# Attention phase: placement of the output-evacuation stages (O_AT) within the five-block step of the scalar and vector engines

A Trainium2 kernel in raw Bass, reviewed for correctness before it was run.

## The reference

~~~python
import functools
import jax, jax.numpy as jnp
from jax import lax
import numpy as np
D_MODEL = 1024
BATCH = 1
SEQ = 1024
DEPTH = 2
GRID_W = 64
CTX_LEN = 256
N_MIXERS = 4
NORM_EPS = 1e-6
FNET_GROUPS = 4
ATTN_HEAD_DIM = 64
ATTN_Q_HEADS = D_MODEL // ATTN_HEAD_DIM
ATTN_KV_HEADS = 2
ATTN_GROUP = ATTN_Q_HEADS // ATTN_KV_HEADS
WINDOW = 128
ATTN_BLOCK = 128
ROPE_THETA = 10000.0
ROPE_PAIRS = ATTN_HEAD_DIM // 4
CONV_WIDTH = 31
GMLP_CHUNK = 128
GMLP_GROUPS = 4
GMLP_HALF = D_MODEL
D_FF = 4 * D_MODEL
kernel_name = 'hybrid_fourier_swa_conv_gmlp_prefix_dit'
def _rms_norm(x, g):
    xf = x.astype(jnp.float32)
    y = xf * lax.rsqrt(jnp.mean(jnp.square(xf), axis=-1, keepdims=True) + NORM_EPS)
    return (y * g.astype(jnp.float32)).astype(x.dtype)
def _layer_norm(x, g, b):
    xf = x.astype(jnp.float32)
    mu = jnp.mean(xf, axis=-1, keepdims=True)
    var = jnp.mean(jnp.square(xf - mu), axis=-1, keepdims=True)
    y = (xf - mu) * lax.rsqrt(var + NORM_EPS)
    return (y * g.astype(jnp.float32) + b.astype(jnp.float32)).astype(x.dtype)
def _modulate(h, shift, scale):
    return h * (1.0 + scale) + shift
def _axial_rope_tables(rows):
    row = jnp.repeat(jnp.arange(rows, dtype=jnp.float32), GRID_W)
    col = jnp.tile(jnp.arange(GRID_W, dtype=jnp.float32), rows)
    inv = ROPE_THETA ** (-jnp.arange(ROPE_PAIRS, dtype=jnp.float32) / ROPE_PAIRS)
    ang_r = row[:, None] * inv[None, :]
    ang_c = col[:, None] * inv[None, :]
    return (jnp.cos(ang_r), jnp.sin(ang_r), jnp.cos(ang_c), jnp.sin(ang_c))
def _rotate(x, cos, sin):
    x1, x2 = x[..., :ROPE_PAIRS], x[..., ROPE_PAIRS:]
    cos = cos[None, :, None, :]
    sin = sin[None, :, None, :]
    return jnp.concatenate([x1 * cos - x2 * sin, x2 * cos + x1 * sin], axis=-1)
def _apply_axial_rope(x, tabs):
    cr, sr, cc, sc = tabs
    xf = x.astype(jnp.float32)
    half = ATTN_HEAD_DIM // 2
    out = jnp.concatenate([_rotate(xf[..., :half], cr, sr), _rotate(xf[..., half:], cc, sc)], axis=-1)
    return out.astype(x.dtype)
def _fourier_mixer(h, w_out, b_out):
    b, s, _ = h.shape
    hf = h.astype(jnp.float32).reshape(b, s, FNET_GROUPS, D_MODEL // FNET_GROUPS)
    mixed = jnp.fft.fft2(hf, axes=(1, 3), norm='ortho').real
    mixed = mixed.reshape(b, s, D_MODEL).astype(h.dtype)
    return mixed @ w_out + b_out
def _attn_qkv(h, w_qkv, q_g, k_g):
    b, s, _ = h.shape
    nq = ATTN_Q_HEADS * ATTN_HEAD_DIM
    nk = ATTN_KV_HEADS * ATTN_HEAD_DIM
    qkv = h @ w_qkv
    q = _rms_norm(qkv[..., :nq].reshape(b, s, ATTN_Q_HEADS, ATTN_HEAD_DIM), q_g)
    k = _rms_norm(qkv[..., nq:nq + nk].reshape(b, s, ATTN_KV_HEADS, ATTN_HEAD_DIM), k_g)
    v = qkv[..., nq + nk:].reshape(b, s, ATTN_KV_HEADS, ATTN_HEAD_DIM)
    return q, k, v
def _sink_softmax(scores, sink_kg):
    s_sink = jnp.broadcast_to(sink_kg[:, :, None, None], scores.shape[:-1] + (1,))
    p = jax.nn.softmax(jnp.concatenate([scores, s_sink], axis=-1), axis=-1)
    return p[..., :-1]
def _banded_attention(q, k, v, k_ctx, v_ctx, sink_kg):
    b, seq_len = q.shape[0], q.shape[1]
    nb = seq_len // ATTN_BLOCK
    scale = ATTN_HEAD_DIM ** -0.5
    n_band = 3 * ATTN_BLOCK
    qb = q.reshape(b, nb, ATTN_BLOCK, ATTN_KV_HEADS, ATTN_GROUP, ATTN_HEAD_DIM).transpose(1, 0, 2, 3, 4, 5)
    def band(t):
        tb = t.reshape(b, nb, ATTN_BLOCK, ATTN_KV_HEADS, ATTN_HEAD_DIM)
        tp = jnp.pad(tb, ((0, 0), (1, 1), (0, 0), (0, 0), (0, 0)))
        return jnp.concatenate([tp[:, :-2], tp[:, 1:-1], tp[:, 2:]], axis=2).transpose(1, 0, 2, 3, 4)
    kb, vb = band(k), band(v)
    def one_block(args):
        qj, kj, vj, j = args
        qpos = j * ATTN_BLOCK + jnp.arange(ATTN_BLOCK)
        kpos = (j - 1) * ATTN_BLOCK + jnp.arange(n_band)
        valid = (jnp.abs(qpos[:, None] - kpos[None, :]) <= WINDOW) & (kpos >= 0)[None, :] & (kpos < seq_len)[None, :]
        s_win = jnp.einsum('bqkgd,bskd->bkgqs', qj, kj).astype(jnp.float32) * scale
        s_win = jnp.where(valid, s_win, -jnp.inf)
        s_ctx = jnp.einsum('bqkgd,blkd->bkgql', qj, k_ctx).astype(jnp.float32) * scale
        p = _sink_softmax(jnp.concatenate([s_win, s_ctx], axis=-1), sink_kg)
        p_win = p[..., :n_band].astype(vj.dtype)
        p_ctx = p[..., n_band:].astype(v_ctx.dtype)
        return jnp.einsum('bkgqs,bskd->bqkgd', p_win, vj) + jnp.einsum('bkgql,blkd->bqkgd', p_ctx, v_ctx)
    out = lax.map(one_block, (qb, kb, vb, jnp.arange(nb)))
    return out.transpose(1, 0, 2, 3, 4, 5).reshape(b, seq_len, ATTN_Q_HEADS * ATTN_HEAD_DIM)
def _context_attention(qc, kc, vc, sink_kg):
    b, l = qc.shape[0], qc.shape[1]
    scale = ATTN_HEAD_DIM ** -0.5
    qg = qc.reshape(b, l, ATTN_KV_HEADS, ATTN_GROUP, ATTN_HEAD_DIM)
    sc = jnp.einsum('blkgd,bmkd->bkglm', qg, kc).astype(jnp.float32) * scale
    p = _sink_softmax(sc, sink_kg).astype(vc.dtype)
    return jnp.einsum('bkglm,bmkd->blkgd', p, vc).reshape(b, l, ATTN_Q_HEADS * ATTN_HEAD_DIM)
def _window_gqa_mixer(h_lat, h_ctx, rope, w_qkv, q_g, k_g, sink, w_o, with_ctx_out):
    q, k, v = _attn_qkv(h_lat, w_qkv, q_g, k_g)
    q = _apply_axial_rope(q, rope)
    k = _apply_axial_rope(k, rope)
    qc, kc, vc = _attn_qkv(h_ctx, w_qkv, q_g, k_g)
    sink_kg = sink.astype(jnp.float32).reshape(ATTN_KV_HEADS, ATTN_GROUP)
    y_lat = _banded_attention(q, k, v, kc, vc, sink_kg) @ w_o
    y_ctx = _context_attention(qc, kc, vc, sink_kg) @ w_o if with_ctx_out else None
    return y_lat, y_ctx
def _conv_module(h, w_in, b_in, dw, dw_b, ln_g, ln_b, w_out, b_out):
    a = h @ w_in + b_in
    u = a[..., :D_MODEL] * jax.nn.sigmoid(a[..., D_MODEL:])
    u = lax.conv_general_dilated(u, dw[:, None, :].astype(u.dtype), window_strides=(1,),
                                 padding=[(CONV_WIDTH // 2, CONV_WIDTH // 2)],
                                 dimension_numbers=('NWC', 'WIO', 'NWC'),
                                 feature_group_count=D_MODEL) + dw_b
    u = jax.nn.silu(_layer_norm(u, ln_g, ln_b))
    return u @ w_out + b_out
def _chunk_gmlp(h, w_in, b_in, ln_g, ln_b, w_s, b_s, w_out):
    b, s, _ = h.shape
    z = jax.nn.gelu(h @ w_in + b_in)
    u, v = z[..., :GMLP_HALF], z[..., GMLP_HALF:]
    v = _layer_norm(v, ln_g, ln_b)
    nc = s // GMLP_CHUNK
    vc = v.reshape(b, nc, GMLP_CHUNK, GMLP_GROUPS, GMLP_HALF // GMLP_GROUPS)
    sg = jnp.einsum('gpq,bnqgd->bnpgd', w_s, vc) + b_s.T[None, None, :, :, None]
    return (u * sg.reshape(b, s, GMLP_HALF)) @ w_out
def _sq_relu_mlp(h, w1, w2):
    return jnp.square(jax.nn.relu(h @ w1)) @ w2
def setup_inputs(seed: int = 0) -> dict:
    key = jax.random.key(seed)
    ks = iter(jax.random.split(key, 40))
    def nrm(shape, s):
        return jax.random.normal(next(ks), shape, jnp.float32) * s
    n_a, n_b, n_c, n_d = (len(range(m, DEPTH, N_MIXERS)) for m in range(N_MIXERS))
    D = D_MODEL
    qkv_w = (ATTN_Q_HEADS + 2 * ATTN_KV_HEADS) * ATTN_HEAD_DIM
    gd = GMLP_HALF // GMLP_GROUPS
    return {
        'x': nrm((BATCH, SEQ, D), 1.0),
        'c': nrm((BATCH, D), 1.0),
        'ctx': nrm((BATCH, CTX_LEN, D), 1.0),
        'c_ctx': nrm((D,), 1.0),
        'ada_w': nrm((DEPTH, D, 6 * D), 0.5 * D ** -0.5),
        'ada_b': nrm((DEPTH, 6 * D), 0.02),
        'norm1_g': 1.0 + nrm((DEPTH, D), 0.05),
        'norm2_g': 1.0 + nrm((DEPTH, D), 0.05),
        'mlp_w1': nrm((DEPTH, D, D_FF), D ** -0.5),
        'mlp_w2': nrm((DEPTH, D_FF, D), D_FF ** -0.5),
        'fnet_w': nrm((n_a, D, D), D ** -0.5),
        'fnet_b': nrm((n_a, D), 0.02),
        'attn_w_qkv': nrm((n_b, D, qkv_w), D ** -0.5),
        'attn_q_g': 1.0 + nrm((n_b, ATTN_HEAD_DIM), 0.05),
        'attn_k_g': 1.0 + nrm((n_b, ATTN_HEAD_DIM), 0.05),
        'attn_sink': nrm((n_b, ATTN_Q_HEADS), 0.5),
        'attn_w_o': nrm((n_b, D, D), D ** -0.5),
        'conv_w_in': nrm((n_c, D, 2 * D), D ** -0.5),
        'conv_b_in': nrm((n_c, 2 * D), 0.02),
        'conv_dw': nrm((n_c, CONV_WIDTH, D), CONV_WIDTH ** -0.5),
        'conv_dw_b': nrm((n_c, D), 0.02),
        'conv_ln_g': 1.0 + nrm((n_c, D), 0.05),
        'conv_ln_b': nrm((n_c, D), 0.02),
        'conv_w_out': nrm((n_c, D, D), D ** -0.5),
        'conv_b_out': nrm((n_c, D), 0.02),
        'gmlp_w_in': nrm((n_d, D, 2 * GMLP_HALF), D ** -0.5),
        'gmlp_b_in': nrm((n_d, 2 * GMLP_HALF), 0.02),
        'gmlp_ln_g': 1.0 + nrm((n_d, GMLP_HALF), 0.05),
        'gmlp_ln_b': nrm((n_d, GMLP_HALF), 0.02),
        'gmlp_w_s': nrm((n_d, GMLP_GROUPS, GMLP_CHUNK, GMLP_CHUNK), 0.5 * GMLP_CHUNK ** -0.5),
        'gmlp_b_s': 1.0 + nrm((n_d, GMLP_GROUPS, GMLP_CHUNK), 0.1),
        'gmlp_w_out': nrm((n_d, GMLP_HALF, D), GMLP_HALF ** -0.5),
    }
def reference(x, c, ctx, c_ctx, ada_w, ada_b, norm1_g, norm2_g, mlp_w1, mlp_w2,
              fnet_w, fnet_b, attn_w_qkv, attn_q_g, attn_k_g, attn_sink, attn_w_o,
              conv_w_in, conv_b_in, conv_dw, conv_dw_b, conv_ln_g, conv_ln_b, conv_w_out, conv_b_out,
              gmlp_w_in, gmlp_b_in, gmlp_ln_g, gmlp_ln_b, gmlp_w_s, gmlp_b_s, gmlp_w_out):
    ROWS = x.shape[1] // GRID_W
    rope = _axial_rope_tables(ROWS)
    silu_c = jax.nn.silu(c)
    silu_cc = jax.nn.silu(c_ctx)
    h_lat, h_ctx = x, ctx
    for i in range(DEPTH):
        last = i == DEPTH - 1
        kind, li = i % N_MIXERS, i // N_MIXERS
        sh1, sc1, g1, sh2, sc2, g2 = jnp.split((silu_c @ ada_w[i] + ada_b[i])[:, None, :], 6, axis=-1)
        csh1, csc1, cg1, csh2, csc2, cg2 = jnp.split(silu_cc @ ada_w[i] + ada_b[i], 6, axis=-1)
        need_ctx_in = (not last) or kind == 1
        n_lat = _modulate(_rms_norm(h_lat, norm1_g[i]), sh1, sc1)
        n_ctx = _modulate(_rms_norm(h_ctx, norm1_g[i]), csh1, csc1) if need_ctx_in else None
        if kind == 1:
            y_lat, y_ctx = _window_gqa_mixer(n_lat, n_ctx, rope, attn_w_qkv[li], attn_q_g[li], attn_k_g[li],
                                             attn_sink[li], attn_w_o[li], not last)
        else:
            if kind == 0:
                mix = functools.partial(_fourier_mixer, w_out=fnet_w[li], b_out=fnet_b[li])
            elif kind == 2:
                mix = functools.partial(_conv_module, w_in=conv_w_in[li], b_in=conv_b_in[li], dw=conv_dw[li],
                                        dw_b=conv_dw_b[li], ln_g=conv_ln_g[li], ln_b=conv_ln_b[li],
                                        w_out=conv_w_out[li], b_out=conv_b_out[li])
            else:
                mix = functools.partial(_chunk_gmlp, w_in=gmlp_w_in[li], b_in=gmlp_b_in[li], ln_g=gmlp_ln_g[li],
                                        ln_b=gmlp_ln_b[li], w_s=gmlp_w_s[li], b_s=gmlp_b_s[li],
                                        w_out=gmlp_w_out[li])
            y_lat = mix(n_lat)
            y_ctx = mix(n_ctx) if not last else None
        h_lat = h_lat + g1 * y_lat
        h_lat = h_lat + g2 * _sq_relu_mlp(_modulate(_rms_norm(h_lat, norm2_g[i]), sh2, sc2), mlp_w1[i], mlp_w2[i])
        if not last:
            h_ctx = h_ctx + cg1 * y_ctx
            h_ctx = h_ctx + cg2 * _sq_relu_mlp(_modulate(_rms_norm(h_ctx, norm2_g[i]), csh2, csc2),
                                               mlp_w1[i], mlp_w2[i])
    return h_lat
_drawn_inputs = setup_inputs
def setup_inputs(seed=0):
    import zlib
    import numpy as np
    out = dict(_drawn_inputs(seed))
    spreads = {}
    factors = {'ctx': 3.854,
     'norm1_g': 4.644,
     'fnet_b': 8.0,
     'attn_q_g': 8.0,
     'attn_k_g': 8.0,
     'attn_sink': 8.0}
    for name, (base, spread) in spreads.items():
        noise = np.random.default_rng([zlib.crc32(name.encode()), seed]).standard_normal(out[name].shape)
        drawn = base * np.exp(spread * noise) if base else spread * noise
        out[name] = __import__('jax').numpy.asarray(drawn.astype(out[name].dtype))
    for name, factor in factors.items():
        out[name] = (out[name] * factor).astype(out[name].dtype)
    return out
~~~

## The kernel before

This version passed the check below.

Parts that the change does not touch are left out, as marked.

~~~python
import numpy as np
import concourse.bass as bass
from concourse import mybir
from contextlib import ExitStack
F32 = mybir.dt.float32
F32R = mybir.dt.float32r
ALU = mybir.AluOpType
ACT = mybir.ActivationFunctionType
AX = mybir.AxisListType
P = 128
D = 1024
KC = D // P
LAT, CTX = 1024, 256
T = LAT + CTX
NT = T // P
DEPTH = 2
DFF = 4 * D
EPS = 1e-6
HD = 64
HEADS, KVH = 16, 2
QB = LAT // P
KEYS = 3 * P + CTX
GW = 256
BIG = 1e30
PRE = 64
BLOCKS = [(0, 512), (512, 512), (1024, 256)]
V_N1, V_N2, V_ADAB, V_FB, V_C = 0, 16, 32, 128, 136
V_ALL = 152
PIECE = 512
# ... lines 30 to 39 left out
def hybrid_kernel(nc, x, ctxt, vecs, ada0, ada1, w1, w2, fnet_w, wqkv, wo, qkg, sink, dft, rope, masks, eye, out, park, qd):
    ctx = ExitStack()
    with ctx:
        held = ExitStack()
        numbers = []
        def sem(name):
            s = held.enter_context(nc.semaphore(name))
# ... lines 47 to 55 left out
        def sb(name, shape, dt=F32, where=ctx):
            return where.enter_context(nc.sbuf_tensor(name, shape, dt))
        def banks(name, n, where):
            return [where.enter_context(nc.psum_tensor(f"{name}{i}", [P, 512], F32)) for i in range(n)]
# ... lines 60 to 72 left out
        RING = 4
        PIECES = 6 * D // PIECE
        M = PIECE // P
# ... lines 76 to 190 left out
def fnet_mix(nc, sem, sb, banks, x, ctxt, dft, rstd_tm, mod, nh, nl):
    GR = D // GW
    SETS = [([(0, 0)], 0, 0, 0), ([(1, 2)], 0, 256, 0), ([(2, 4), (3, 6)], 1, 0, 0), ([(0, 8)], 1, 256, 1)]
    FIXED = {0: 0, 3: 1}
    with ExitStack() as ph:
# ... lines 196 to 218 left out
        with nc.Block() as block:
# ... lines 220 to 329 left out
            def _(pe):
                pe.wait_ge(s_tl, 4)
                with pe.Fori(0, GR) as g:
# ... lines 333 to 342 left out
                    TERMS = [(cs, kt) for cs in range(2) for kt in range(2)]
# ... lines 344 to 362 left out
def fnet_out(nc, sem, sb, banks, x, ctxt, fnet_w, ada1, vec, svec, ones, mod, g1b, ident, nh, nl, ht):
    UNITS, SLOTS, UW = 6, 3, 4 * PIECE
    M = PIECE // P
    STEPS = [(u, kk, c) for u in range(UNITS) for kk in range(4 if u < 2 else 2) for c in range(2)]
    NS = len(STEPS)
    STEPS_TO = [sum(1 for s in STEPS if s[0] <= u) for u in range(UNITS)]
    with ExitStack() as ph:
# ... lines 370 to 375 left out
        XS = SLOTS * UW // D
# ... lines 377 to 528 left out
def mlp(nc, sem, sb, banks, layer, nblocks, w1, w2, mod, meanw, eps, nh, nl, ht):
    PAIRS = DFF // (2 * P)
    TB = BLOCKS[:nblocks]
    NB = nblocks
    N = f"l{layer}_"
# ... lines 534 to 670 left out
def norm_out(nc, sem, sb, banks, layer, park, mod, meanw, eps, nh, nl, ht):
    with ExitStack() as ph:
# ... lines 673 to 678 left out
        UN = [(b, t0, n, k) for b, (t0, n) in enumerate(BLOCKS) for k in range(KC)]
# ... lines 680 to 705 left out
                    act.activation(nh[:, k, t0:t0 + n], tn[u % 2][:, 0:n], ACT.Copy).then_inc(s_nh, 1)
            @block.vector
            def _(dve):
                def low(u):
                    _, t0, n, k = UN[u]
                    dve.wait_ge(s_nh, u + 1)
                    lo_part(dve, nl[:, k, t0:t0 + n], tn[u % 2][:, 0:n], nh[:, k, t0:t0 + n]).then_inc(s_nl, 1)
                for u, (b, t0, n, k) in enumerate(UN):
                    if k == 0:
                        dve.wait_ge(s_std, b + 1)
                        dve.reciprocal(rb[b % 2][:, 0:n], rb[b % 2][:, 0:n]).then_inc(s_rb, 1)
                        dve.wait_ge(s_rb, b + 1)
                    if u >= 2:
                        dve.wait_ge(s_nl, u - 1)
                    dve.tensor_tensor(tn[u % 2][:, 0:n], ht[:, k, t0:t0 + n], rb[b % 2][:, 0:n], ALU.mult).then_inc(s_t, 1)
                    if u >= 1:
                        low(u - 1)
                low(len(UN) - 1)
            @block.tensor
            def _(pe):
                for u, (b, t0, n, k) in enumerate(UN):
                    pe.wait_ge(s_sq, u + 1)
                    pe.matmul(ms_ps[b][:, 0:n], meanw[:], sq[k % 2][:, 0:n], start=(k == 0), stop=(k == KC - 1)).then_inc(s_ms, 1)
def qkv(nc, sem, sb, banks, wqkv, qkg, rope, ident, eps, nh, nl, qd, kh, kl, vs):
    KV0 = D
    COLS = [(KV0, 2 * KVH * HD), (0, 512), (512, 512)]
    UNITS = [(0, t) for t in range(NT)] + [(c, t) for c in (1, 2) for t in range(QB)]
    HB = 8
    first = {c: min(u for u, (cc, _) in enumerate(UNITS) if cc == c) for c in range(3)}
    with ExitStack() as ph:
        wf = sb("qwf", [P, KC // 2, 512], where=ph)
        wh = sb("qwh", [P, KC, 512], F32R, where=ph)
        wl = sb("qwl", [P, KC, 512], F32R, where=ph)
        g = sb("qkg_sb", [P, 2, HD], where=ph)
        ct = sb("ct", [P, 2, NT, HD], where=ph)
        st = sb("st", [P, 2, NT, HD], where=ph)
        raw = [sb(f"raw{i}", [P, 512], where=ph) for i in range(2)]
        tmp = sb("qtmp", [P, 512], where=ph)
        qo = [sb(f"qo{i}", [P, 512], where=ph) for i in range(2)]
        kr = sb("kr", [P, NT, KVH, 2, HD], where=ph)
        ss = sb("ss", [P, 2, HB], where=ph)
        p_ps, tr_ps = banks("qkv_ps", 3, ph), banks("ktr_ps", 2, ph)
        s_rope, s_g, s_tabs, s_w, s_wh, s_wl = (sem("k_" + n) for n in ("rope", "g", "tabs", "w", "wh", "wl"))
        s_p, s_raw, s_sq, s_ss, s_std, s_dv, s_done, s_vh, s_vl = (sem("k_" + n) for n in (
            "prod", "raw", "sq", "ss", "std", "dv", "done", "vh", "vl"))
        s_tr, s_kh, s_kl, s_pad = (sem("k_" + n) for n in ("tr", "kh", "kl", "pad"))
        s_q = [sem(f"k_q{i}") for i in range(2)]
        ropev = wf[:].rearrange("p a b -> p (a b)")[:, 0:2 * NT * HD].rearrange("p (a t d) -> p a t d", a=2, t=NT)
        def halves(ap):
            return ap.rearrange("p h (a s c) -> p h a s c", a=2, s=2)
        with nc.Block() as block:
            @block.sync
            def _(sp):
                sp.dma_start(ropev, rope).then_inc(s_rope, 16)
                sp.dma_start(g[:].rearrange("p a d -> p (a d)"), qkg).then_inc(s_g, 16)
                sp.wait_ge(s_tabs, 10)
                n = 0
                for c0, w in COLS:
                    for hf in range(2):
                        if n:
                            sp.wait_ge(s_wl, n)
                        src = wqkv[512 * hf:512 * hf + 512, c0:c0 + w].rearrange("(k p) n -> p k n", p=P)
                        sp.dma_start(wf[:, :, 0:w], src).then_inc(s_w, 16)
                        n += 1
            @block.gpsimd
            def _(pool):
                for b in (0, QB + 1):
                    pool.memset(f32(kh[:, :, b * P:(b + 1) * P]), 0.0).then_inc(s_pad, 1)
                    pool.memset(f32(kl[:, :, b * P:(b + 1) * P]), 0.0).then_inc(s_pad, 1)
                    pool.memset(f32(vs[:, b]), 0.0).then_inc(s_pad, 1)
                for u in range(NT, len(UNITS)):
                    c, t = UNITS[u]
                    pool.wait_ge(s_done, u + 1)
                    pool.dma_start(qd[t, 2 * (c - 1):2 * c].rearrange("a p n -> p a n"),
                                   qo[u % 2][:].rearrange("p (a n) -> p a n", a=2)).then_inc(s_q[u % 2], 16)
                for i in range(2):
                    pool.wait_ge(s_q[i], 16 * QB)
            @block.scalar
            def _(act):
                def weights(c):
                    w = COLS[c][1]
                    for hf in range(2):
                        act.wait_ge(s_w, 16 * (2 * c + hf + 1))
                        if c and hf == 0:
                            act.wait_ge(s_p, first[c])
                        act.activation(wh[:, 4 * hf:4 * hf + 4, 0:w], wf[:, :, 0:w], ACT.Copy).then_inc(s_wh, 1)
                weights(0)
                for u, (c, t) in enumerate(UNITS):
                    if u == first[c] and c:
                        weights(c)
                    w = COLS[c][1]
                    nq = KVH * HD if c == 0 else 512
                    H = nq // HD
                    act.wait_ge(s_p, u + 1)
                    if u >= 2:
                        act.wait_ge(s_done, u - 1)
                    act.activation(raw[u % 2][:, 0:w], p_ps[u % 3][:, 0:w], ACT.Copy).then_inc(s_raw, 1)
                    if u >= 1:
                        act.wait_ge(s_done, u)
                    act.activation(tmp[:, 0:nq], p_ps[u % 3][:, 0:nq], ACT.Square).then_inc(s_sq, 1)
                    if c == 0:
                        tb = t + 1 if t < QB else t + 2
                        v = raw[u % 2][:, 128:256].rearrange("p (a d) -> p a d", a=KVH)
                        act.wait_ge(s_raw, u + 1)
                        act.activation(vs[:, tb, :, 0:HD], v, ACT.Copy).then_inc(s_vh, 1)
                    act.wait_ge(s_ss, u + 1)
                    act.activation(ss[:, u % 2, 0:H], ss[:, u % 2, 0:H], ACT.Sqrt, bias=eps[:], scale=1.0 / HD).then_inc(s_std, 1)
                for t in range(NT):
                    for gg in range(KVH):
                        i = t * KVH + gg
                        tb = t + 1 if t < QB else t + 2
                        act.wait_ge(s_tr, i + 1)
                        act.activation(kh[:, gg, tb * P:(tb + 1) * P], tr_ps[i % 2][:, 0:P], ACT.Copy).then_inc(s_kh, 1)
            @block.vector
            def _(dve):
                chain = [0]
                def link(ins):
                    chain[0] += 1
                    ins.then_inc(s_dv, 1)
                    dve.wait_ge(s_dv, chain[0])
                dve.wait_ge(s_rope, 16)
                dve.wait_ge(s_g, 16)
                link(dve.tensor_scalar_mul(g[:, 0], g[:, 0], -HD ** -0.5))
                for a in range(2):
                    gb = g[:, a:a + 1, :].to_broadcast([P, NT, HD])
                    dve.tensor_tensor(ct[:, a], ropev[:, 0], gb, ALU.mult).then_inc(s_tabs, 1)
                    for ax in range(2):
                        for s in range(2):
                            lanes = slice(32 * ax + 16 * s, 32 * ax + 16 * s + 16)
                            partner = slice(32 * ax + 16 * (1 - s), 32 * ax + 16 * (1 - s) + 16)
                            dve.tensor_tensor(st[:, a, :, lanes], ropev[:, 1, :, lanes], g[:, a:a + 1, partner].to_broadcast([P, NT, 16]),
                                              ALU.mult).then_inc(s_tabs, 1)
                dve.wait_ge(s_tabs, 10)
                def weights(c):
                    w = COLS[c][1]
                    for hf in range(2):
                        dve.wait_ge(s_wh, 2 * c + hf + 1)
                        lo_part(dve, wl[:, 4 * hf:4 * hf + 4, 0:w], wf[:, :, 0:w], wh[:, 4 * hf:4 * hf + 4, 0:w]).then_inc(s_wl, 1)
                weights(0)
                for u, (c, t) in enumerate(UNITS):
                    if u == first[c] and c:
                        weights(c)
                    nq = KVH * HD if c == 0 else 512
                    H = nq // HD
                    q = raw[u % 2][:, 0:nq].rearrange("p (h d) -> p h d", d=HD)
                    m = tmp[:, 0:nq].rearrange("p (h d) -> p h d", d=HD)
                    a = 1 if c == 0 else 0
                    dve.wait_ge(s_sq, u + 1)
                    dve.reduce_sum(ss[:, u % 2, 0:H], m, axis=AX.X).then_inc(s_ss, 1)
                    if c == 0:
                        tb = t + 1 if t < QB else t + 2
                        dve.wait_ge(s_vh, u + 1)
                        lo_part(dve, vs[:, tb, :, HD:2 * HD], raw[u % 2][:, 128:256].rearrange("p (a d) -> p a d", a=KVH),
                                vs[:, tb, :, 0:HD]).then_inc(s_vl, 1)
                    dve.wait_ge(s_std, u + 1)
                    link(dve.reciprocal(ss[:, u % 2, 0:H], ss[:, u % 2, 0:H]))
                    dve.wait_ge(s_raw, u + 1)
                    link(dve.tensor_tensor(q, q, ss[:, u % 2, 0:H].rearrange("p (h o) -> p h o", o=1).to_broadcast([P, H, HD]), ALU.mult))
                    for s in range(2):
                        r = st[:, a, t:t + 1, :].to_broadcast([P, H, HD])
                        ins = dve.tensor_tensor(halves(m)[:, :, :, s, :], halves(q)[:, :, :, 1 - s, :], halves(r)[:, :, :, s, :], ALU.mult)
                    link(ins)
                    dst = kr[:, t, :, 0, :] if c == 0 else qo[u % 2][:].rearrange("p (h d) -> p h d", d=HD)
                    if c and u - NT >= 2:
                        dve.wait_ge(s_q[u % 2], 16 * ((u - NT) // 2))
                    link(dve.tensor_tensor(dst, q, ct[:, a, t:t + 1, :].to_broadcast([P, H, HD]), ALU.mult))
                    if c == 0:
                        dve.tensor_tensor(kr[:, t, :, 1, :], dst, m, ALU.add)
                    dve.tensor_tensor(dst, dst, m, ALU.add).then_inc(s_done, 1)
                for t in range(NT):
                    for gg in range(KVH):
                        i = t * KVH + gg
                        tb = t + 1 if t < QB else t + 2
                        dve.wait_ge(s_kh, i + 1)
                        lo_part(dve, kl[:, gg, tb * P:(tb + 1) * P], tr_ps[i % 2][:, 0:P], kh[:, gg, tb * P:(tb + 1) * P]).then_inc(s_kl, 1)
            @block.tensor
            def _(pe):
                for u, (c, t) in enumerate(UNITS):
                    if u == first[c]:
                        pe.wait_ge(s_wl, 2 * c + 2)
                    if u >= 3:
                        pe.wait_ge(s_sq, u - 2)
                    w = COLS[c][1]
                    for k in range(KC):
                        cols = slice(t * P, (t + 1) * P)
                        last = mm3(pe, p_ps[u % 3][:, 0:w], (nh[:, k, cols], nl[:, k, cols]), (wh[:, k, 0:w], wl[:, k, 0:w]),
                                   k == 0, k == KC - 1)
                    last.then_inc(s_p, 1)
                pe.wait_ge(s_done, NT)
                for t in range(NT):
                    for gg in range(KVH):
                        i = t * KVH + gg
                        if i >= 2:
                            pe.wait_ge(s_kl, i - 1)
                        pe.transpose(tr_ps[i % 2][:, 0:P], kr[:, t, gg].rearrange("p a d -> p (a d)"), ident[:]).then_inc(s_tr, 1)
def attention(nc, sem, sb, banks, masks, sink, ident, qd, kh, kl, vs, nh, nl):
    PAIRS = QB // 2
    NQ = 8
    KB = KEYS // P
    W = 3 * P
    O_AT = (1, 2, 3)
    SETS = 4
    with ExitStack() as ph:
        mstore = sb("mstore", [P, QB, 2, P], where=ph)
        mask = sb("mask", [P, KEYS], where=ph)
        nsink, zero4 = sb("nsink", [P, HEADS], where=ph), sb("zero4", [P, 4], where=ph)
        qb = sb("qb", [P, 4, 4, 2, HD], where=ph)
        qs = [sb(f"qs{i}", [P, 512], F32R, where=ph) for i in range(2)]
        vw = [sb(f"vw{i}", [P, 3, KVH, 2 * HD], F32R, where=ph) for i in range(2)]
        sc = sb("sc", [P, SETS, 4, KEYS + 1], where=ph)
        mn, den = sb("mn", [P, SETS, 4], where=ph), sb("den", [P, SETS, 4], where=ph)
        pth = [sb(f"pth{i}", [P, 512], F32R, where=ph) for i in range(2)]
        ptl = [sb(f"ptl{i}", [P, 512], F32R, where=ph) for i in range(2)]
        ot, of = sb("ot", [HD, 512], where=ph), sb("of", [P, 2, P], where=ph)
        s_ps = [ph.enter_context(nc.psum_tensor(f"s_ps{i}", [P, 1024], F32)) for i in range(2)]
        t_ps, o_ps = banks("t_ps", 2, ph), banks("pv_ps", 2, ph)
        q_ps = t_ps[0]
        def bank(kb):
            return t_ps[kb % 2 if kb < 4 else 1]
        s_ms, s_sk, s_ns, s_z, s_m0, s_mask, s_vw, s_held = (sem("t_" + n) for n in (
            "mstore", "sink", "nsink", "zero", "mask0", "mask", "vw", "held"))
        s_qb = [sem(f"t_qb{i}") for i in range(4)]
        s_qtr, s_qh, s_qs, s_sc, s_s, s_col, s_e, s_rd, s_p = (sem("t_" + n) for n in (
            "qtr", "qh", "qs", "scores", "masked", "sinkcol", "exp", "rden", "prob"))
        s_pt, s_ph, s_pl, s_o, s_ot, s_of, s_oh, s_ol = (sem("t_" + n) for n in ("ptr", "pth", "ptl", "pv", "ot", "of", "oh", "ol"))
        def at(jj, n, c, k):
            return jj * (NQ * c) + (PRE + c * n + k)
        def schedule(eng, whole_a, part_q, step):
            for n in range(2):
                part_q(0, n)
                whole_a(0, n)
            part_q(0, 2)
            step(0, 0, True, True, start=True)
            with eng.Fori(0, PAIRS - 1) as jj:
                for n in range(1, NQ + 1):
                    step(jj, n, True, True)
            for n in range(1, NQ):
                step(PAIRS - 1, n, n + 2 < NQ, n + 3 < NQ)
        with nc.Block() as block:
            @block.sync
            def _(sp):
                sp.dma_start(mstore[:], masks).then_inc(s_ms, 16)
                sp.dma_start(nsink[:], sink).then_inc(s_sk, 16)
                with sp.Fori(0, QB) as j:
                    for i in range(4):
                        sp.wait_ge(s_qtr, j * 4 + (PRE + i - 3))
                        for twice in range(2):
                            sp.dma_start(qb[:, i, :, twice, :], qd[bass.ds(j, 1), i].rearrange("a p (h d) -> p (a h) d", d=HD)).then_inc(s_qb[i], 16)
            @block.gpsimd
            def _(pool):
                pool.memset(zero4[:], 0.0).then_inc(s_z, 1)
                for s in (s_qtr, s_qh, s_qs, s_sc, s_s, s_col, s_e, s_rd, s_p, s_pt, s_ph, s_pl, s_o, s_ot, s_of, s_oh, s_ol):
                    pool.sem_inc(s, PRE)
                pool.wait_ge(s_z, 1)
                pool.wait_ge(s_ns, 1)
                def column(jj, n):
                    i, h0 = n % SETS, 4 * (n % 4)
                    pool.wait_ge(s_pt, at(jj, n, KB, -(SETS - 1) * KB))
                    pool.tensor_tensor(sc[:, i, :, KEYS], nsink[:, h0:h0 + 4], zero4[:], ALU.add).then_inc(s_col, 1)
                def part_a(jj, n, more=True):
                    i = n % SETS
                    if more:
                        column(jj, n + 1)
                    pool.wait_ge(s_rd, at(jj, n, 1, 1))
                    for h in range(4):
                        pool.tensor_tensor(sc[:, i, h, 0:KEYS], sc[:, i, h, 0:KEYS], den[:, i, h:h + 1].to_broadcast([P, KEYS]),
                                           ALU.mult).then_inc(s_p, 1)
                def step(jj, n, with_a, with_q, start=False):
                    if with_a:
                        part_a(jj, n + 2, with_q)
                column(0, 0)
                schedule(pool, part_a, lambda jj, n: None, step)
            @block.scalar
            def _(act):
                def part_q(jj, n):
                    act.wait_ge(s_qtr, at(jj, n, 1, 1))
                    act.wait_ge(s_sc, at(jj, n, 4, -4))
                    act.activation(qs[n % 2][:], q_ps[:], ACT.Copy).then_inc(s_qh, 1)
                def head(jj, n, h):
                    i = n % SETS
                    if h == 0:
                        act.wait_ge(s_col, at(jj, n, 1, 1))
                    act.wait_ge(s_s, at(jj, n, 4, h + 1))
                    act.activation(sc[:, i, h, :], sc[:, i, h, :], ACT.Exp, scale=-1.0, bias=mn[:, i, h:h + 1],
                                   accum_out=den[:, i, h:h + 1]).then_inc(s_e, 1)
                def part_o(jj, n):
                    act.wait_ge(s_o, at(jj, n, KB, KB))
                    act.wait_ge(s_of, at(jj, n, 1, 0))
                    act.activation(ot[:], o_ps[n % 2][0:HD, :], ACT.Copy).then_inc(s_ot, 1)
                def step(jj, n, with_a, with_q, start=False):
                    for kb in range(KB):
                        slot = (n + kb) % 2
                        act.wait_ge(s_pt, at(jj, n, KB, kb + 1))
                        act.wait_ge(s_o, at(jj, n, KB, kb - 1))
                        act.activation(pth[slot][:], bank(kb)[:], ACT.Copy).then_inc(s_ph, 1)
                        if kb and with_a:
                            head(jj, n + 2, kb - 1)
                        if kb == O_AT[0] - 1 and not start:
                            part_o(jj, n - 1)
                        if kb == 3 and with_q:
                            part_q(jj, n + 3)
                schedule(act, lambda jj, n: [head(jj, n, h) for h in range(4)], part_q, step)
                part_o(PAIRS - 1, NQ - 1)
            @block.vector
            def _(dve):
                dve.wait_ge(s_sk, 16)
                dve.tensor_scalar_mul(nsink[:], nsink[:], -1.0).then_inc(s_ns, 1)
                dve.memset(mask[:], 0.0).then_inc(s_m0, 1)
                dve.wait_ge(s_m0, 1)
                dve.wait_ge(s_ns, 1)
                dve.wait_ge(s_ms, 16)
                def part_q(jj, n):
                    low = qs[n % 2][HD:P, :]
                    dve.wait_ge(s_qh, at(jj, n, 1, 1))
                    dve.tensor_tensor(low, q_ps[HD:P, :], f32(low), ALU.subtract).then_inc(s_qs, 1)
                def head(jj, n, h):
                    i, h0, dj = n % SETS, 4 * (n % 4), n // 4
                    if n % 4 == 0 and h == 0:
                        dve.wait_ge(s_s, at(jj, n, 4, 0))
                        dve.wait_ge(s_o, at(jj, n, KB, -4 * KB))
                        dve.tensor_scalar_mul(vw[dj % 2][:], f32(vs[:, bass.ds(jj * 2 + dj, 3)]), 1.0).then_inc(s_vw, 1)
                        for side in range(2):
                            dve.tensor_scalar_mul(mask[:, 2 * side * P:(2 * side + 1) * P],
                                                  mstore[:, bass.ds(jj * 2 + dj, 1), side].rearrange("p a n -> p (a n)"), 1.0).then_inc(s_mask, 1)
                        dve.wait_ge(s_mask, jj * 4 + (2 * dj + 2))
                    dve.wait_ge(s_sc, at(jj, n, 4, h + 1))
                    dve.wait_ge(s_pt, at(jj, n, KB, -(SETS - 1) * KB))
                    dve.sem_inc(s_held, 1)
                    dve.tensor_tensor_reduce(out=sc[:, i, h, 0:KEYS], in0=s_ps[h % 2][:, P:P + KEYS], in1=mask[:], scale=1.0,
                                             scalar=nsink[:, h0 + h:h0 + h + 1], op0=ALU.add, op1=ALU.min,
                                             accum_out=mn[:, i, h:h + 1]).then_inc(s_s, 1)
                def recip(jj, n):
                    i = n % SETS
                    dve.wait_ge(s_e, at(jj, n, 4, 4))
                    dve.reciprocal(den[:, i], den[:, i]).then_inc(s_rd, 1)
                def part_o(jj, n, stage):
                    c0 = 2 * (n % 4)
                    cols = bass.ds(jj * (2 * P) + (n // 4) * P, P)
                    if stage == 0:
                        dve.wait_ge(s_ot, at(jj, n, 1, 1))
                        hi = ot[:].rearrange("p (c s q) -> p c s q", c=2, s=2)
                        lo = o_ps[n % 2][HD:P, :].rearrange("p (c s q) -> p c s q", c=2, s=2)
                        for s in range(2):
                            ins = dve.tensor_tensor(of[HD * s:HD * s + HD], lo[:, :, s, :], hi[:, :, s, :], ALU.add)
                        ins.then_inc(s_of, 1)
                    elif stage == 1:
                        dve.wait_ge(s_of, at(jj, n, 1, 1))
                        dve.tensor_scalar_mul(nh[:, c0:c0 + 2, cols], of[:], 1.0).then_inc(s_oh, 1)
                    else:
                        dve.wait_ge(s_oh, at(jj, n, 1, 1))
                        lo_part(dve, nl[:, c0:c0 + 2, cols], of[:], nh[:, c0:c0 + 2, cols]).then_inc(s_ol, 1)
                def step(jj, n, with_a, with_q, start=False):
                    for kb in range(KB):
                        slot = (n + kb) % 2
                        dve.wait_ge(s_ph, at(jj, n, KB, kb + 1))
                        lo_part(dve, ptl[slot][:], bank(kb)[:], pth[slot][:]).then_inc(s_pl, 1)
                        if kb == 0 and (with_a or n + 1 < NQ):
                            recip(jj, n + 1)
                        if kb in O_AT and not start:
                            part_o(jj, n - 1, kb - O_AT[0])
                        if kb < 4 and with_a:
                            head(jj, n + 2, kb)
                        if kb == 3 and with_q:
                            part_q(jj, n + 3)
                def whole_a(jj, n):
                    for h in range(4):
                        head(jj, n, h)
                    if n == 0:
                        recip(jj, n)
                schedule(dve, whole_a, part_q, step)
                for stage in range(3):
                    part_o(PAIRS - 1, NQ - 1, stage)
            @block.tensor
            def _(pe):
                def part_q(jj, n):
                    i = n % 4
                    pe.wait_ge(s_qb[i], jj * 64 + (n // 4 + 1) * 32)
                    pe.wait_ge(s_qs, at(jj, n, 1, 0))
                    for h in range(4):
                        last = pe.transpose(q_ps[:, h * P:(h + 1) * P], qb[:, i, h].rearrange("p a d -> p (a d)"), ident[:])
                    last.then_inc(s_qtr, 1)
                def head(jj, n, h):
                    g, dj = (n % 4) // 2, n // 4
                    if h == 0:
                        pe.wait_ge(s_qs, at(jj, n, 1, 1))
                    pe.wait_ge(s_s, at(jj, n, 4, h - 1))
                    q = qs[n % 2][:, h * P:(h + 1) * P]
                    win = bass.ds(jj * (2 * P) + dj * P, W)
                    ctxk = slice((QB + 2) * P, (QB + 4) * P)
                    pe.matmul(s_ps[h % 2][:, P:P + W], q, kh[:, g, win], start=True, stop=False)
                    pe.matmul(s_ps[h % 2][:, P:P + W], q, kl[:, g, win], start=False, stop=True)
                    pe.matmul(s_ps[h % 2][:, P + W:P + KEYS], q, kh[:, g, ctxk], start=True, stop=False)
                    pe.matmul(s_ps[h % 2][:, P + W:P + KEYS], q, kl[:, g, ctxk], start=False, stop=True).then_inc(s_sc, 1)
                def values(jj, n, kb):
                    g, slot, o = (n % 4) // 2, (n + kb) % 2, o_ps[n % 2]
                    if kb == 0:
                        pe.wait_ge(s_of, at(jj, n, 1, -1))
                        pe.wait_ge(s_vw, jj * 2 + (n // 4 + 1))
                    pe.wait_ge(s_pl, at(jj, n, KB, kb + 1))
                    v = vw[(n // 4) % 2][:, kb, g, :] if kb < 3 else vs[:, QB + 2 + kb - 3, g, :]
                    pe.matmul(o[:], v, pth[slot][:], start=(kb == 0), stop=False)
# ... lines 1107 to 1132 left out
def attn_out(nc, sem, sb, banks, wo, park, mod, nh, nl, ht):
    TB = BLOCKS[:2]
# ... lines 1135 to 1258 left out
def kernel(**inputs):
# ... lines 1260 to 1285 left out
    args = [nc.dram_tensor(n, v.shape, mybir.dt.from_np(v.dtype), kind="ExternalInput").ap() for n, v in arrays.items()]
    out = nc.dram_tensor("out", (LAT, D), F32, kind="ExternalOutput").ap()
    park = nc.dram_tensor("park", (P, KC, LAT), F32, kind="Internal").ap()
    qd = nc.dram_tensor("queries", (QB, HEADS // 4, P, 4 * HD), F32, kind="Internal").ap()
# ... lines 1290 to 1293 left out
~~~

## The change

Each attention step walks five key blocks, and the finished output of the previous group of four heads is drained from PSUM during the current step. The change moves that drain one block later. The scalar engine copies the high half at block 1 instead of 0, and the vector engine runs its add, rounding and low-part stages at blocks 2, 3 and 4 instead of 1, 2 and 3. The early blocks of a step are left to the probability evacuation and the score reduction, so the drain should interfere less with the critical chain.

~~~diff
--- before.py
+++ after.py
@@ -902,9 +902,9 @@
     PAIRS = QB // 2
     NQ = 8
     KB = KEYS // P
     W = 3 * P
-    O_AT = (1, 2, 3)
+    O_AT = (2, 3, 4)
     SETS = 4
     with ExitStack() as ph:
         mstore = sb("mstore", [P, QB, 2, P], where=ph)
         mask = sb("mask", [P, KEYS], where=ph)
~~~

## The check

The check is the build for the chip, then a run in the instruction-level simulator with its race detector on. The run must end, and the outputs must be finite and agree with the reference within bounds. The ways it can end:

A. it passes
B. a data race: two accesses to the same memory (SBUF, PSUM or DRAM) that nothing orders, a PSUM bank conflict among them
C. a semaphore race: a wait that different increments can meet, or an increment or clear that is not ordered with a wait and can change what the wait sees
D. deadlock or hang: instructions wait on each other for ever, whether the build finds the cycle, the simulator stops, or the run times out
E. NaN or inf turns up in an output or on the way
F. wrong values: finite, but they differ from the reference by more than the check allows
G. a read of memory that was never written or still holds another tile's data, or an access out of bounds
H. the build refuses the kernel: no space, an operand or instruction that the hardware rules do not allow, or a check of the builder such as low-precision accumulation
I. the chip stops the program with an error

## The review, before the run

**What moves.** `KB = KEYS // P = 640 // 128 = 5`, so `kb` runs from 0 to 4 and `O_AT = (2, 3, 4)` still fits. `kb - O_AT[0]` gives stages 0, 1, 2, each once per step. The scalar test `kb == O_AT[0] - 1` now fires at `kb == 1`. The counts of `s_ot`, `s_of`, `s_oh` and `s_ol` stay at one per group: 31 inside steps (the `start` step has none) plus one in the epilogue, so 32.

**Deadlock, scalar side.** In step n, `part_o(n-1)` waits for `s_o` at 5(n-1)+5 = 5n. The `pth` copy at `kb = 1` has already waited for `at(jj, n, KB, 0)`, which is also 5n. It then waits for `s_of` at n-1, which stage 0 of n-2 raises at DVE step n-1, block 2. `s_o` at 5n implies `values(n-1, 4)`, hence `s_pl(n-1, 4)`, which DVE issues after that stage. Neither wait adds a new dependency.

**Deadlock, vector side.** Stage 0 at block 2 waits for `s_ot`. Block 2 has already waited for `s_ph(n, 2)`, and the scalar engine raises that after `part_o(n-1)`. Stages 1 and 2 wait only on DVE's own earlier increments. The heads and `s_held` therefore gain no blocking wait.

**Deadlock, PE side.** `values(n+1, 0)` waits for `s_of` at PRE+n, raised in DVE step n, block 2. It also needs `s_pl(n+1, 0)`, which comes later in DVE order.

**`o_ps`.** PE reuses the bank of n-1 only at n+1, behind `pe.wait_ge(s_of, at(jj, n, 1, -1))`. That follows both the scalar read (through `s_ot`) and the vector read. Once `s_o` has reached 5n, PE writes only the other bank during step n. No PSUM conflict appears.

**`ot`.** The scalar engine writes it after `s_of` of n-2, and DVE reads it after `s_ot`. Safe.

**`of`, inside the loop.** Stage 2 reads it at block 4 of step n, and stage 0 rewrites it at block 2 of step n+1. Between them, `lo_part(n+1, 0)` raises `s_pl`, PE raises `s_o` to 5(n+1)+1, the scalar engine waits for that at block 2 and raises `s_ph`, and DVE waits for it. Ordered.

**`of`, in the epilogue: least trusted.** In step 7, stage 2 of group 6 now follows `lo_part(7, 4)`. The next DVE instruction is stage 0 of group 7, which overwrites `of` after waiting only for `s_ot`. Before the change, stage 2 preceded `lo_part(7, 4)`, and the chain `s_pl` to `s_o` to `s_ot` covered its read. Now no semaphore covers that read, since nothing shown waits on `s_ol`.

What remains is write-after-read on one in-order queue; the Trainium skill (PSUM page) states that the VectorE queue is strict FIFO. The passing kernel already has this shape in `qkv`: `dve.tensor_tensor(kr[:, t, :, 1, :], dst, m, ALU.add)` reads `dst`, and the next instruction, `dve.tensor_tensor(dst, dst, m, ALU.add)`, writes it with no wait. The check accepted that. The explicit `s_s` wait before the `mask` rewrite shows caution elsewhere, so some doubt stays. The write-after-write on `of` is covered, because stage 1 waited for `s_of`.

**`nh`, `nl`.** Stage 2 waits for `s_oh` before reading `nh`. The epilogue completes all three stages of group 7 before the block ends. Column indices depend on n and jj, not on `kb`.

**Semaphores.** Each moved semaphore keeps one incrementing engine after the PRE offset set by Pool. The highest value on the KB-scaled ones stays 64 + 5·32 = 224. No clear moves.

**Shapes, dtypes, numerics.** The same instructions run on the same operands in another order, so results should match bit for bit. Every `of` and `ot` read still follows its write.

**Not visible.** The PE `step` is left out. `s_held` is raised in the same head order, and no shown reader uses it to order the drain.

Chances: A 82, B 8, C 2, D 4, E 0.5, F 1.5, G 0.5, H 1, I 0.5.

Forecast: A

## The result

The version failed with a data race.

~~~text
RaceCondition: Single-core race (core 0)
WRITE(of) without proper synchronization with prior op READ(of) which is DVE instruction #1905, but this WRITE is only synchronized with DVE instructions through #1904.
Prior Instruction I-6747 : DVE TensorTensor wait:S[t_oh]>=95 out=[dt.float32r@nl_set+6016:[[10240, 128], [1280, 2], [1, 128]]] in=[dt.float32@of_set:[[256, 128], [1, 256]], dt.float32@nh_set+6016:[[10240, 128], [1280, 2], [1, 128]]] op=AluOpType.subtract  update:S[t_ol]++1
Current Instruction I-6749 : DVE TensorTensor wait:S[t_ot]>=96 out=[dt.float32@of_set:[[256, 64], [1, 256]]] in=[dt.float32@pv_ps1_set+32768:[[512, 64], [256, 2], [1, 128]], dt.float32@ot_set:[[512, 64], [256, 2], [1, 128]]] op=AluOpType.add 
~~~

## The repair

A later version passed the same check. Against the failing version:

~~~diff
--- before.py
+++ after.py
@@ -727,134 +727,133 @@
                     pe.wait_ge(s_sq, u + 1)
                     pe.matmul(ms_ps[b][:, 0:n], meanw[:], sq[k % 2][:, 0:n], start=(k == 0), stop=(k == KC - 1)).then_inc(s_ms, 1)
 def qkv(nc, sem, sb, banks, wqkv, qkg, rope, ident, eps, nh, nl, qd, kh, kl, vs):
     KV0 = D
     COLS = [(KV0, 2 * KVH * HD), (0, 512), (512, 512)]
     UNITS = [(0, t) for t in range(NT)] + [(c, t) for c in (1, 2) for t in range(QB)]
     HB = 8
     first = {c: min(u for u, (cc, _) in enumerate(UNITS) if cc == c) for c in range(3)}
     with ExitStack() as ph:
-        wf = sb("qwf", [P, KC // 2, 512], where=ph)
+        wf = sb("qwf", [P, KC, 512], where=ph)
+        ropev = sb("rope_sb", [P, 2, NT, HD], where=ph)
         wh = sb("qwh", [P, KC, 512], F32R, where=ph)
         wl = sb("qwl", [P, KC, 512], F32R, where=ph)
         g = sb("qkg_sb", [P, 2, HD], where=ph)
         ct = sb("ct", [P, 2, NT, HD], where=ph)
         st = sb("st", [P, 2, NT, HD], where=ph)
         raw = [sb(f"raw{i}", [P, 512], where=ph) for i in range(2)]
-        tmp = sb("qtmp", [P, 512], where=ph)
+        tmp = [sb(f"qtmp{i}", [P, 512], where=ph) for i in range(2)]
         qo = [sb(f"qo{i}", [P, 512], where=ph) for i in range(2)]
         kr = sb("kr", [P, NT, KVH, 2, HD], where=ph)
         ss = sb("ss", [P, 2, HB], where=ph)
         p_ps, tr_ps = banks("qkv_ps", 3, ph), banks("ktr_ps", 2, ph)
-        s_rope, s_g, s_tabs, s_w, s_wh, s_wl = (sem("k_" + n) for n in ("rope", "g", "tabs", "w", "wh", "wl"))
+        s_rope, s_g, s_tabs, s_used, s_wh, s_wl = (sem("k_" + n) for n in ("rope", "g", "tabs", "wused", "wh", "wl"))
+        s_w = [sem(f"k_w{i}") for i in range(2)]
         s_p, s_raw, s_sq, s_ss, s_std, s_dv, s_done, s_vh, s_vl = (sem("k_" + n) for n in (
             "prod", "raw", "sq", "ss", "std", "dv", "done", "vh", "vl"))
         s_tr, s_kh, s_kl, s_pad = (sem("k_" + n) for n in ("tr", "kh", "kl", "pad"))
         s_q = [sem(f"k_q{i}") for i in range(2)]
-        ropev = wf[:].rearrange("p a b -> p (a b)")[:, 0:2 * NT * HD].rearrange("p (a t d) -> p a t d", a=2, t=NT)
+        def keys_after(u):
+            x, per = u - NT, KVH * NT / (2 * QB)
+            return [(i, i // KVH, i % KVH) for i in range(int(x * per), int((x + 1) * per))] if u >= NT else []
         def halves(ap):
             return ap.rearrange("p h (a s c) -> p h a s c", a=2, s=2)
         with nc.Block() as block:
             @block.sync
             def _(sp):
-                sp.dma_start(ropev, rope).then_inc(s_rope, 16)
-                sp.dma_start(g[:].rearrange("p a d -> p (a d)"), qkg).then_inc(s_g, 16)
-                sp.wait_ge(s_tabs, 10)
-                n = 0
-                for c0, w in COLS:
+                for c, (c0, w) in enumerate(COLS):
                     for hf in range(2):
-                        if n:
-                            sp.wait_ge(s_wl, n)
+                        if c:
+                            sp.wait_ge(s_wl, KC * (c - 1) + 4 * hf + 4)
                         src = wqkv[512 * hf:512 * hf + 512, c0:c0 + w].rearrange("(k p) n -> p k n", p=P)
-                        sp.dma_start(wf[:, :, 0:w], src).then_inc(s_w, 16)
-                        n += 1
+                        sp.dma_start(wf[:, 4 * hf:4 * hf + 4, 0:w], src).then_inc(s_w[hf], 16)
+                    if c == 0:
+                        sp.dma_start(ropev[:], rope).then_inc(s_rope, 16)
+                        sp.dma_start(g[:].rearrange("p a d -> p (a d)"), qkg).then_inc(s_g, 16)
             @block.gpsimd
             def _(pool):
                 for b in (0, QB + 1):
                     pool.memset(f32(kh[:, :, b * P:(b + 1) * P]), 0.0).then_inc(s_pad, 1)
                     pool.memset(f32(kl[:, :, b * P:(b + 1) * P]), 0.0).then_inc(s_pad, 1)
                     pool.memset(f32(vs[:, b]), 0.0).then_inc(s_pad, 1)
                 for u in range(NT, len(UNITS)):
                     c, t = UNITS[u]
                     pool.wait_ge(s_done, u + 1)
                     pool.dma_start(qd[t, 2 * (c - 1):2 * c].rearrange("a p n -> p a n"),
                                    qo[u % 2][:].rearrange("p (a n) -> p a n", a=2)).then_inc(s_q[u % 2], 16)
                 for i in range(2):
                     pool.wait_ge(s_q[i], 16 * QB)
             @block.scalar
             def _(act):
                 def weights(c):
                     w = COLS[c][1]
-                    for hf in range(2):
-                        act.wait_ge(s_w, 16 * (2 * c + hf + 1))
-                        if c and hf == 0:
-                            act.wait_ge(s_p, first[c])
-                        act.activation(wh[:, 4 * hf:4 * hf + 4, 0:w], wf[:, :, 0:w], ACT.Copy).then_inc(s_wh, 1)
+                    for k in range(KC):
+                        act.wait_ge(s_w[k // 4], 16 * (c + 1))
+                        if c:
+                            if k < KC - 1:
+                                act.wait_ge(s_used, (KC - 1) * (c - 1) + k + 1)
+                            else:
+                                act.wait_ge(s_p, first[c])
+                        act.activation(wh[:, k, 0:w], wf[:, k, 0:w], ACT.Copy).then_inc(s_wh, 1)
                 weights(0)
                 for u, (c, t) in enumerate(UNITS):
-                    if u == first[c] and c:
-                        weights(c)
                     w = COLS[c][1]
                     nq = KVH * HD if c == 0 else 512
                     H = nq // HD
                     act.wait_ge(s_p, u + 1)
                     if u >= 2:
                         act.wait_ge(s_done, u - 1)
                     act.activation(raw[u % 2][:, 0:w], p_ps[u % 3][:, 0:w], ACT.Copy).then_inc(s_raw, 1)
-                    if u >= 1:
-                        act.wait_ge(s_done, u)
-                    act.activation(tmp[:, 0:nq], p_ps[u % 3][:, 0:nq], ACT.Square).then_inc(s_sq, 1)
+                    act.activation(tmp[u % 2][:, 0:nq], p_ps[u % 3][:, 0:nq], ACT.Square).then_inc(s_sq, 1)
                     if c == 0:
                         tb = t + 1 if t < QB else t + 2
                         v = raw[u % 2][:, 128:256].rearrange("p (a d) -> p a d", a=KVH)
                         act.wait_ge(s_raw, u + 1)
                         act.activation(vs[:, tb, :, 0:HD], v, ACT.Copy).then_inc(s_vh, 1)
                     act.wait_ge(s_ss, u + 1)
                     act.activation(ss[:, u % 2, 0:H], ss[:, u % 2, 0:H], ACT.Sqrt, bias=eps[:], scale=1.0 / HD).then_inc(s_std, 1)
-                for t in range(NT):
-                    for gg in range(KVH):
-                        i = t * KVH + gg
-                        tb = t + 1 if t < QB else t + 2
+                    for i, kt, gg in keys_after(u):
+                        tb = kt + 1 if kt < QB else kt + 2
                         act.wait_ge(s_tr, i + 1)
                         act.activation(kh[:, gg, tb * P:(tb + 1) * P], tr_ps[i % 2][:, 0:P], ACT.Copy).then_inc(s_kh, 1)
+                    if c < 2 and u + 2 == first[c + 1]:
+                        weights(c + 1)
             @block.vector
             def _(dve):
                 chain = [0]
                 def link(ins):
                     chain[0] += 1
                     ins.then_inc(s_dv, 1)
                     dve.wait_ge(s_dv, chain[0])
+                def weights(c):
+                    w = COLS[c][1]
+                    for k in range(KC):
+                        dve.wait_ge(s_wh, KC * c + k + 1)
+                        lo_part(dve, wl[:, k, 0:w], wf[:, k, 0:w], wh[:, k, 0:w]).then_inc(s_wl, 1)
+                weights(0)
                 dve.wait_ge(s_rope, 16)
                 dve.wait_ge(s_g, 16)
                 link(dve.tensor_scalar_mul(g[:, 0], g[:, 0], -HD ** -0.5))
                 for a in range(2):
                     gb = g[:, a:a + 1, :].to_broadcast([P, NT, HD])
                     dve.tensor_tensor(ct[:, a], ropev[:, 0], gb, ALU.mult).then_inc(s_tabs, 1)
                     for ax in range(2):
                         for s in range(2):
                             lanes = slice(32 * ax + 16 * s, 32 * ax + 16 * s + 16)
                             partner = slice(32 * ax + 16 * (1 - s), 32 * ax + 16 * (1 - s) + 16)
                             dve.tensor_tensor(st[:, a, :, lanes], ropev[:, 1, :, lanes], g[:, a:a + 1, partner].to_broadcast([P, NT, 16]),
                                               ALU.mult).then_inc(s_tabs, 1)
                 dve.wait_ge(s_tabs, 10)
-                def weights(c):
-                    w = COLS[c][1]
-                    for hf in range(2):
-                        dve.wait_ge(s_wh, 2 * c + hf + 1)
-                        lo_part(dve, wl[:, 4 * hf:4 * hf + 4, 0:w], wf[:, :, 0:w], wh[:, 4 * hf:4 * hf + 4, 0:w]).then_inc(s_wl, 1)
-                weights(0)
                 for u, (c, t) in enumerate(UNITS):
-                    if u == first[c] and c:
-                        weights(c)
                     nq = KVH * HD if c == 0 else 512
                     H = nq // HD
                     q = raw[u % 2][:, 0:nq].rearrange("p (h d) -> p h d", d=HD)
-                    m = tmp[:, 0:nq].rearrange("p (h d) -> p h d", d=HD)
+                    m = tmp[u % 2][:, 0:nq].rearrange("p (h d) -> p h d", d=HD)
                     a = 1 if c == 0 else 0
                     dve.wait_ge(s_sq, u + 1)
                     dve.reduce_sum(ss[:, u % 2, 0:H], m, axis=AX.X).then_inc(s_ss, 1)
                     if c == 0:
                         tb = t + 1 if t < QB else t + 2
                         dve.wait_ge(s_vh, u + 1)
                         lo_part(dve, vs[:, tb, :, HD:2 * HD], raw[u % 2][:, 128:256].rearrange("p (a d) -> p a d", a=KVH),
                                 vs[:, tb, :, 0:HD]).then_inc(s_vl, 1)
                     dve.wait_ge(s_std, u + 1)
@@ -866,50 +865,52 @@
                         ins = dve.tensor_tensor(halves(m)[:, :, :, s, :], halves(q)[:, :, :, 1 - s, :], halves(r)[:, :, :, s, :], ALU.mult)
                     link(ins)
                     dst = kr[:, t, :, 0, :] if c == 0 else qo[u % 2][:].rearrange("p (h d) -> p h d", d=HD)
                     if c and u - NT >= 2:
                         dve.wait_ge(s_q[u % 2], 16 * ((u - NT) // 2))
                     link(dve.tensor_tensor(dst, q, ct[:, a, t:t + 1, :].to_broadcast([P, H, HD]), ALU.mult))
                     if c == 0:
                         dve.tensor_tensor(kr[:, t, :, 1, :], dst, m, ALU.add)
                     dve.tensor_tensor(dst, dst, m, ALU.add).then_inc(s_done, 1)
-                for t in range(NT):
-                    for gg in range(KVH):
-                        i = t * KVH + gg
-                        tb = t + 1 if t < QB else t + 2
+                    for i, kt, gg in keys_after(u):
+                        tb = kt + 1 if kt < QB else kt + 2
                         dve.wait_ge(s_kh, i + 1)
                         lo_part(dve, kl[:, gg, tb * P:(tb + 1) * P], tr_ps[i % 2][:, 0:P], kh[:, gg, tb * P:(tb + 1) * P]).then_inc(s_kl, 1)
+                    if c < 2 and u + 2 == first[c + 1]:
+                        weights(c + 1)
             @block.tensor
             def _(pe):
                 for u, (c, t) in enumerate(UNITS):
-                    if u == first[c]:
-                        pe.wait_ge(s_wl, 2 * c + 2)
                     if u >= 3:
                         pe.wait_ge(s_sq, u - 2)
                     w = COLS[c][1]
+                    leaving = c < 2 and u + 1 == first[c + 1]
                     for k in range(KC):
                         cols = slice(t * P, (t + 1) * P)
+                        if u == first[c]:
+                            pe.wait_ge(s_wl, KC * c + k + 1)
                         last = mm3(pe, p_ps[u % 3][:, 0:w], (nh[:, k, cols], nl[:, k, cols]), (wh[:, k, 0:w], wl[:, k, 0:w]),
                                    k == 0, k == KC - 1)
-                    last.then_inc(s_p, 1)
-                pe.wait_ge(s_done, NT)
-                for t in range(NT):
-                    for gg in range(KVH):
-                        i = t * KVH + gg
+                        if k == KC - 1:
+                            last.then_inc(s_p, 1)
+                        elif leaving:
+                            last.then_inc(s_used, 1)
+                    for i, kt, gg in keys_after(u):
+                        pe.wait_ge(s_done, kt + 1)
                         if i >= 2:
                             pe.wait_ge(s_kl, i - 1)
-                        pe.transpose(tr_ps[i % 2][:, 0:P], kr[:, t, gg].rearrange("p a d -> p (a d)"), ident[:]).then_inc(s_tr, 1)
+                        pe.transpose(tr_ps[i % 2][:, 0:P], kr[:, kt, gg].rearrange("p a d -> p (a d)"), ident[:]).then_inc(s_tr, 1)
 def attention(nc, sem, sb, banks, masks, sink, ident, qd, kh, kl, vs, nh, nl):
     PAIRS = QB // 2
     NQ = 8
     KB = KEYS // P
     W = 3 * P
-    O_AT = (2, 3, 4)
+    O_AT = (1, 2, 3)
     SETS = 4
     with ExitStack() as ph:
         mstore = sb("mstore", [P, QB, 2, P], where=ph)
         mask = sb("mask", [P, KEYS], where=ph)
         nsink, zero4 = sb("nsink", [P, HEADS], where=ph), sb("zero4", [P, 4], where=ph)
         qb = sb("qb", [P, 4, 4, 2, HD], where=ph)
         qs = [sb(f"qs{i}", [P, 512], F32R, where=ph) for i in range(2)]
         vw = [sb(f"vw{i}", [P, 3, KVH, 2 * HD], F32R, where=ph) for i in range(2)]
         sc = sb("sc", [P, SETS, 4, KEYS + 1], where=ph)
~~~

## Which parts matter

Each of these was run through the same check:

- only the part of the repair at lines 736 to 743 (from `wf = sb("qwf", [P, KC // 2, 512], where=ph)`) of the failing version: was refused by the build ("AssertionError: in_.size() = 131072, out.size() = 262144 in_.shape = (128, 4, 256), out.shape = (128, 8, 256) /   line 1291, in kernel: hybrid_kernel(nc, *args, out, park, qd) /   line 185, in hybrid_kernel: qkv(nc, sem, sb, banks, wqkv, qkg, rope, ident, eps, nh, nl, qd, kh, kl, vs)")
- the repair without its part at lines 813 to 847 (from `for t in range(NT):`) of the failing version: was refused by the build ("AssertionError: tensor_tensor free size mismatch: AP[0] has 1024 elements per partition, AP[1] has 2048 elements per partition /   line 820, in qkv: @block.vector /   line 845, in _: weights(0)")
- the repair without its part at lines 884 to 906 (from `if u == first[c]:`) of the failing version: failed with a data race ("RaceCondition: Single-core race (core 0) / READ(qwh) without proper synchronization with prior op WRITE(qwh) which is Activation instruction #559, but this READ is only synchronized with Activation instructions through #558. / Prior Instruction I-3508 : ACT Activation wait:S[k_w0]>=16 out=[dt.float32r@qwh_set+1024:[[4096, 128], [1, 256]]] in=[dt.float32@qwf_set+1024:[[4096, 128], [1, 256]], 0, 1, 0] func=ActivationFunctionType.Copy  update:S[k_wh]++1")

## Why

**The pair.** Both instructions are in the attention phase on the vector engine, and both touch `of`.

- The prior one waits for `t_oh` at 95. With `PRE = 64`, `at(jj, n, 1, 1)` is 8·jj + 64 + n + 1, so 95 means jj = 3, n = 6. Its output offset agrees: `c0 = 2 * (6 % 4) = 4` and the column is 3·256 + 128 = 896, so 4·1280 + 896 = 6016. It is stage 2 of group 6, the `lo_part` that reads `of` and raises `s_ol`.
- The current one waits for `t_ot` at 96, so jj = 3, n = 7. It is the first half of stage 0 of group 7, in the epilogue `part_o(PAIRS - 1, NQ - 1, stage)`. It overwrites 64 partitions of `of`.

**Order of events after the change.** `O_AT = (2, 3, 4)` puts stage 2 at `kb == 4`. In the last step (n = 7) the vector engine issues `lo_part(dve, ptl[slot][:], ...)` for block 4, which raises `s_pl`, and only then stage 2 of group 6. The schedule ends there, so stage 0 of group 7 comes next.

Its only wait is `s_ot`. That value is reached through `s_pl`, the last value matmuls, `s_o` at 224 and the scalar engine's copy into `ot`. The chain starts at the block-4 `lo_part`, one vector instruction before the read of `of`. This fits the message: the read is #1905, the write is synchronised only through #1904. Nothing shown waits for `s_ol`.

**Why the loop body is clean.** Inside the loop, stage 0 of the next group runs at block 2 of the next step. Before it, the vector engine has issued `lo_part` of block 0, later than stage 2. The scalar engine's block-2 wait on `s_o` and the vector wait on `s_ph` carry that completion back. The epilogue has no such step in between.

**Why the version before passed.** With `O_AT = (1, 2, 3)`, stage 2 of group 6 sits at block 3, ahead of the block-4 `lo_part`. The `s_pl`–`s_o`–`s_ot` chain then starts after the read and covers it.

**The repair.** The line that removes this fault is `O_AT = (1, 2, 3)`. No listed partial run isolates it, but the failing version differs from the passing version before it in that line alone, so restoring it gives a version known to pass. It is a cure: the read is again ahead of an instruction whose completion the write waits for.

Everything else in the repair rewrites `qkv` (weight streaming by k, doubled `tmp`, transposes moved into the unit loop) and has nothing to do with `of`. The three partial runs show only that the pieces of that rewrite need one another. Two were refused over sizes of `wf`. The third left PE waiting for `2 * c + 2` on an `s_wl` that now rises eight times per column set, and it raced on `qwh`.

**Smallest alternative, not run.** Keep `O_AT = (2, 3, 4)` and put `dve.wait_ge(s_ol, at(PAIRS - 1, NQ - 2, 1, 1))`, which is 95, before the epilogue's three stages.

**Not settled.** The checker accepts a similar pair in `qkv`: `dve.tensor_tensor(kr[:, t, :, 1, :], dst, m, ALU.add)` followed by the in-place `dve.tensor_tensor(dst, dst, m, ALU.add)`. There the writer itself reads the same bytes through the same pattern, and here it does not. Whether that is the reason is not shown. The definition of `lo_part` and the PE line that raises `s_o` are left out; their roles are inferred from the message and the waits.

## On a chip

Probably only the checker objects to this instance. By the model on the Trainium skill's VectorE page, an instruction whose PSUM input starts in another quadrant than the last PSUM read is held until all earlier Vector instructions finish; stage 0 reads `o_ps` from partition 64, and the `lo_part` before it appears to read its PSUM bank from partition 0. That page calls the rule a model, and no chip run is shown.

## The review in hindsight

The review found the exact pair, called it the least trusted place and wrote "Now no semaphore covers that read", yet forecast A with 8 for B.

"What remains is write-after-read on one in-order queue" is true as it stands; the step that went wrong is to count that, backed by strict FIFO, as probably enough for the check. FIFO fixes the order of issue. It was not checked that issue order counts as synchronisation for a read still in flight.

The second support was the `qkv` pair and "The check accepted that." The precedent is real, but it was taken as the same shape. In `qkv` the writer reads the very bytes it overwrites, through one pattern. In the epilogue the writer takes its inputs from `o_ps` and `ot` and writes 64 of the 128 partitions.

The code held a closer precedent pointing the other way. In `norm_out`, `dve.wait_ge(s_nl, u - 1)` makes the vector engine wait for its own `low(u - 2)` before rewriting `tn[u % 2]`. The scalar engine's read of `tn` was already ordered by `s_nh`, so for the reads of `tn` shown, what that wait adds is a same-engine write-after-read order. The `s_s` wait before the `mask` rewrite, which the review mentioned as a reason for doubt but gave little weight, has the same purpose.

## What to carry to other kernels

When a stage moves within a pipelined step, recheck the epilogue as well as the steady loop: an ordering borrowed from a later instruction's semaphore can be lost where no further step follows. For each buffer rewritten by the engine that reads it, find an explicit drain of that engine between the two, or the semaphore that the read itself, or a later compute instruction of that engine, raises on completion and that the write waits for, directly or through other engines' waits; a bare `sem_inc` with no such wait or drain before it does not count, since by the Trainium skill's PSUM page the sequencer only waits for prior instructions to be dispatched, not to complete. Here the simulator did not accept queue order alone between a read and a following overwrite on the same engine. Before an accepted pair elsewhere is taken as a precedent, compare its operands as well.
